# A change to a kernel

A Trainium2 kernel in raw Bass for eight cores. Each change is traced through the code before it is run; then its result is given, and at the end why.

## The inputs

From the reference program:

~~~python
D_MODEL = 2048
BATCH = 1
SEQ = 16384
DEPTH = 1
DEC_BATCH = 4
DEC_SEQ = 2048
PAST_LEN = 128
ATTN_WIDTH = D_MODEL // 2
HEAD_DIM = 64
N_HEADS = ATTN_WIDTH // HEAD_DIM
POOL_WIDTH = D_MODEL - ATTN_WIDTH
POOL_WINDOWS = (2, 4, 8, 16)
N_POOL_GROUPS = len(POOL_WINDOWS)
POOL_GROUP = POOL_WIDTH // N_POOL_GROUPS
DILATED_PATTERNS = ((128, 1), (512, 4), (2048, 16))
D_FF = 4 * D_MODEL
IN_WIDTH = 3 * ATTN_WIDTH + POOL_WIDTH
EPS = 1e-6
NEG = -1e30
kernel_name = "hybrid_dilated_attn_multiscale_pool_encoder"
def setup_inputs(seed: int = 0) -> dict:
    key = jax.random.key(seed)
    ks = jax.random.split(key, 11)
    f32 = jnp.float32
    x_prompt = jax.random.normal(ks[0], (BATCH, SEQ, D_MODEL), f32)
    x_sample = jax.random.normal(ks[1], (DEC_BATCH, DEC_SEQ, D_MODEL), f32)
    ln1_g = 1.0 + 0.02 * jax.random.normal(ks[2], (DEPTH, D_MODEL), f32)
    w_in = jax.random.normal(ks[3], (DEPTH, D_MODEL, IN_WIDTH), f32) * D_MODEL ** -0.5
    pool_w = jax.random.normal(ks[4], (DEPTH, N_POOL_GROUPS, POOL_GROUP, POOL_GROUP), f32) * POOL_GROUP ** -0.5
    pool_scale = 1.0 + 0.1 * jax.random.normal(ks[5], (DEPTH, POOL_WIDTH), f32)
    w_out = jax.random.normal(ks[6], (DEPTH, D_MODEL, D_MODEL), f32) * D_MODEL ** -0.5
    ln2_g = 1.0 + 0.02 * jax.random.normal(ks[7], (DEPTH, D_MODEL), f32)
    w1 = jax.random.normal(ks[8], (DEPTH, D_MODEL, D_FF), f32) * D_MODEL ** -0.5
    w2 = jax.random.normal(ks[9], (DEPTH, D_FF, D_MODEL), f32) * D_FF ** -0.5
    final_g = 1.0 + 0.02 * jax.random.normal(ks[10], (D_MODEL,), f32)
    return {"x_prompt": x_prompt, "x_sample": x_sample, "ln1_g": ln1_g, "w_in": w_in,
            "pool_w": pool_w, "pool_scale": pool_scale, "w_out": w_out, "ln2_g": ln2_g,
            "w1": w1, "w2": w2, "final_g": final_g}
~~~

## The kernel

This version passes the check below. Parts that the changes do not touch are left out, as marked.

~~~python
import contextlib
import numpy as np
import concourse.bass as bass
import concourse.mybir as mybir
from concourse.bass_utils import run_bass_kernel_spmd
F32 = mybir.dt.float32
BF16 = mybir.dt.bfloat16
U8 = mybir.dt.uint8
AF = mybir.ActivationFunctionType
ALU = mybir.AluOpType
D = 2048
DFF = 8192
EPS = 1e-6
NCORES = 8
KB = 1024
NREG = 7168
SEQ = [2, 3, 4, 5, 6, 7, 0, 1, 8, 9]
UNIT_ROW = (0, 1024, 4096)
HOME = {0: 0, 1: 1024, 2: 2048, 3: 5120, 4: 6144}
ROW_R2, ROW_L3 = 3072, 4096
NSTEP = 96
NSTEPS = 3 * NSTEP
LAG = 3
NPAIR = 24
KINDS = (16, 1, 4)
def step_of(i):
    u, r = divmod(i, NSTEP)
    hp, st = divmod(r, 12)
    return u, hp, st, KINDS[st % 3], st // 3
WEIGHT = {"K": 8, "Q": 8, "V": 8, "U": 8, "OP": 8, "F1": 8, "F2": 8, "MX": 2, "UH": 2, "S2": 2, "SF": 2}
# ... lines 31 to 34 left out
    for ev in dense:
# ... lines 36 to 45 left out
    def keys(s, following):
        for m in range(8):
            evs.extend([("K", s, m, 0), ("K", s, m, 1)])
            if m == 3:
                evs.extend([("S", s), ("R", s)])
                if s == 9:
                    evs.append(("SH",))
            if m % 2 == 1 and following and (s or m in (3, 5)):
                evs.append(("X", s + 1, m // 2 if s else (m + 1) // 2))
    def values(s, following):
        for j in range(4):
            for n in range(2):
                evs.extend([("V", s, j, n, 0), ("V", s, j, n, 1)])
            if following:
                evs.append(("X", s + 1, j))
    def queries(u):
        for m in range(8):
            for half in range(2):
                evs.extend([("Q", u, m, half, 0), ("Q", u, m, half, 1)])
# ... lines 65 to 79 left out
def stage_pooling():
    evs, pool = [("UH", m) for m in range(8)], []
    for G in range(12):
        u, g = divmod(G, 4)
        tiles = [(0, 0), (1, 0), (0, 1), (1, 1)] if u and not g else [(0, 0), (0, 1), (1, 0), (1, 1)]
        for n, (mm, half) in enumerate(tiles):
            while pool and pool[0][1] <= 2 * G + mm - 2:
                evs.append(pool.pop(0))
            for p in range(2):
                evs.append(("U", u, 2 * g + mm, half, p))
                if pool:
                    evs.append(pool.pop(0))
            mixing = ("MX", G - 2, 1, n) if n < 2 else ("MX", G - 1, 0, n - 2)
            if mixing[1] >= 0:
                while any(po[1] <= 2 * mixing[1] + 1 for po in pool):
# ... lines 95 to 101 left out
def stage_unit(u):
    a, last = [], None
    for m in range(16):
        for half in range(2):
            a.append(("OP", u, m, half, 0))
            if last:
                a.append(("SQ1", u) + last)
            a.append(("OP", u, m, half, 1))
            last = (m, half)
            if u == 0 and m in (2, 3):
                a.append(("MX", 11, m - 2, half))
    a.append(("SQ1", u) + last)
    fn = [("FN", u - 1, m, half) for m in range(16) for half in range(2)] if u else []
    for hf in range(2):
        for f in range(32):
            for half in range(2):
                a += [("F1", u, 32 * hf + f, half, 0), ("F1", u, 32 * hf + f, half, 1)]
                if fn and f >= 8 and not hf:
                    a.append(fn.pop(0))
            if not hf and f == 5:
                a += [("S2", u, 0), ("S2", u, 1)]
        last = None
        for m in range(16):
            for half in range(2):
                for p in range(4):
                    a.append(("F2", u, hf, m, half, p))
                    if p == 1 and hf and last:
                        a.append(("SQ2", u) + last)
                last = (m, half)
        if hf:
            a += [("SQ2", u) + last, ("SF", u, 0), ("SF", u, 1)]
    return a
PRE = 4
def program_order():
    p1 = stage_projection()
    pb, pool = stage_pooling()
    out = p1 + pb[:16] + spread(pb[16:], 0, NSTEP, 4)
    at = NSTEP
    for k in range(PRE):
        out.append(("AT", at + k))
        if k < 2:
            out.append(("MX", 10, 1, k))
        out += pool[2 * k:2 * k + 2]
    out += pool[2 * PRE:]
    at += PRE
    for u in range(3):
        d = stage_unit(u)
        end = (u + 2) * NSTEP + LAG if u < 2 else at
        if end > at:
            out += spread(d[:-50], at, end, 2) + d[-50:]
            at = end
        else:
            out += d
    return out, len(p1)
ORDER, P1_LEN = program_order()
SPLIT = {"K": 2, "Q": 2, "V": 2, "U": 2, "OP": 2, "F1": 2, "F2": 4}
ON_ACT = ("V", "S", "R", "SH", "MX", "F1", "S2", "SF")
ON_DVE = ("K", "Q", "UH", "U", "OP", "F2")
def group_of(ev):
    return ev[:-1] if ev[0] in SPLIT else ev
def count_groups():
    no, bk, before, evicted = {}, {}, {}, {}
    turn = {}
    n = {"act": 0, "dve": 0}
    for pos, ev in enumerate(ORDER):
        if ev[0] not in ON_ACT and ev[0] not in ON_DVE:
            continue
        g = group_of(ev)
        if g not in no:
            no[g] = len(no)
            bk[g] = no[g] % 8 if pos < P1_LEN else 6 + no[g] % 2
            before[g] = turn.get(bk[g])
            e = "act" if ev[0] in ON_ACT else "dve"
            n[e] += 1
            evicted[g] = (e, n[e])
            turn[bk[g]] = evicted[g]
        if pos < P1_LEN:
            end1 = (len(no), dict(n))
    return no, bk, before, evicted, end1
NO, BANK, BEFORE, EVICTED, END1 = count_groups()
def count_x():
    uses = {}
    for pos, ev in enumerate(ORDER):
        g = group_of(ev)
        if ev[0] in ("OP", "F2", "FN") and g not in uses:
            uses[g] = len(uses)
    return uses
NXB = 5
XUSE = count_x()
def count_w():
    tiles, first, last = {}, {}, {}
    for pos, ev in enumerate(ORDER):
        keys = []
        if ev[0] == "OP":
            keys = [("WO", ev[1], ev[2])]
        elif ev[0] == "F1":
            keys = [("W1", ev[1], ev[2])]
        elif ev[0] == "F2":
            keys = [("W2", ev[1], ev[2], ev[3], c) for c in range(2)]
        for k in keys:
            if k not in tiles:
                tiles[k] = len(tiles)
            last[tiles[k]] = NO[group_of(ev)] + 1
    return tiles, last
NWR = 6
WNO, WLAST = count_w()
WLIST = list(WNO)
def k_stores(s):
    return sum(2 if t in (4, 5) else 1 for t in range(s))
def v_copies(s, j):
    per = (0, 0, 1, 1, 1, 1, 2, 2, 0, 0)
    return sum(4 * per[t] for t in range(s)) + per[s] * j
def sums_of(t):
    return 8 * (t // 8) + max(t % 8, 1)
def v_stores(vt):
    return sum(1 for t in range(vt % 2, vt, 2) if t // 4 not in (6, 7))
class Engine:
    def __init__(self, e):
        self.e, self.seen = e, {}
    def wait_ge(self, s, v):
        if v > 0 and self.seen.get(s.name, 0) < v:
            self.seen[s.name] = v
            self.e.wait_ge(s, v)
def build_program():
    nc = bass.Bass("TRN2", target_bir_lowering=False)
    def din(name, shape, dt=F32):
        return nc.dram_tensor(name, list(shape), dt, kind="ExternalInput").ap()
    def dsc(name, shape, dt):
        return nc.dram_tensor(name, list(shape), dt).ap()
# ... lines 231 to 244 left out
    y = nc.dram_tensor("y", [3, 16, 2, 128, 512], F32, kind="ExternalOutput").ap()
    KT = dsc("KT", [8, 128, NREG], BF16)
    VA = dsc("VA", [NREG, 2048], BF16)
    QT = dsc("QT", [3, 8, 128, 1024], BF16)
    HB = dsc("HB", [6, 128, 8192], BF16)
    RRD = dsc("RRD", [6, 128, 512], F32)
    CAT = dsc("CAT", [3, 16, 128, 1024], BF16)
    X1D = dsc("X1D", [3, 16, 2, 128, 512], F32)
    X2D = dsc("X2D", [3, 16, 2, 128, 512], F32)
    WTB = dsc("WTB", [8, 128, 1536], BF16)
    stack = contextlib.ExitStack()
    TOP = 206 * KB + 512
    arena = stack.enter_context(nc.sbuf_tensor("arena", [128, TOP], U8))
    def view(off, shape, dt):
        n = 1
        for v in shape[1:]:
            n *= v
        nbytes = n * (4 if dt == F32 else 2)
        assert off % 4 == 0 and off + nbytes <= TOP, (off, nbytes)
        ap = arena[:, off:off + nbytes].bitcast(dt)
        if len(shape) == 3:
            ap = ap.rearrange("p (a b) -> p a b", b=shape[2])
        elif len(shape) == 4:
            ap = ap.rearrange("p (a b c) -> p a b c", b=shape[2], c=shape[3])
        return ap
    def small(name, shape, dt=F32):
        return stack.enter_context(nc.sbuf_tensor(name, shape, dt))
    def sem(name):
        return stack.enter_context(nc.semaphore(name))
    def sems(name, n):
        return [sem("%s%d" % (name, k)) for k in range(n)]
    g1, g2, gf = small("g1_sb", [128, 16]), small("g2_sb", [128, 16]), small("gf_sb", [128, 16])
    psc, vx, mab = small("psc_sb", [128, 8]), small("vx_sb", [128, 40]), small("mab_sb", [128, 2])
# ... lines 278 to 281 left out
    ps = stack.enter_context(nc.psum_tensor("ps", [128, 4096], F32))
    def bank(b):
        return ps[:, 512 * b:512 * b + 512]
    WQ = view(0, [128, 8, 16, 128], BF16)
# ... lines 286 to 289 left out
    WK = view(64 * KB, [128, 8, 16, 128], BF16)
# ... lines 291 to 296 left out
    WV = view(148 * KB, [128, 2, 16, 512], BF16)
# ... lines 298 to 300 left out
    WU = view(0, [128, 8, 16, 128], BF16)
    hU = [view(32 * KB + 16 * KB * k, [128, 16, 512], BF16) for k in range(3)]
    UTW = 1040
    ut = [view(80 * KB + 4160 * k, [128, UTW], F32) for k in range(2)]
    sa = view(80 * KB + 8320, [128, UTW], F32)
    xh = view(96 * KB, [128, 16, 48], F32)
# ... lines 307 to 313 left out
    mxs = [view(138 * KB + 2 * KB * k, [128, 1024], BF16) for k in range(2)]
    rrU = [view((134, 142)[k] * KB, [128, 2, 512], F32) for k in range(2)]
    uh = view(93 * KB, [128, 8, 48], F32)
    R = [view(32 * KB * k, [128, 16, 1024], BF16) for k in range(3)]
# ... lines 318 to 331 left out
    wt = [view(o + 3 * KB * k, [128, 1536], BF16) for k in range(2)]; o += 6 * KB
    NPT = 4
    pt = [view(o + 2 * KB * k, [128, 1024], BF16) for k in range(NPT)]; o += 2 * KB * NPT
    rc = view(o, [128, 1024], F32); o += 4 * KB
    aost = view(o, [128, 1024], BF16); o += 2 * KB
    assert o <= TOP, o
    def xk(m, half):
        n = 2 * m + half
        base = 32 * KB * ((2 + 2) % 3) if n < 16 else 150 * KB
        return view(base + 2 * KB * (n % 16), [128, 512], F32)
    c_ld = sems("c_ld", 6)
    c_one = sem("c_one")
    c_wtb = sem("c_wtb")
    wk_ld, wq_ld, wu_ld = sems("wk_ld", 8), sems("wq_ld", 8), sem("wu_ld")
    wv_ld = sems("wv_ld", 2)
    x_ld = sems("x_ld", 2)
    sq_rdy, h_rdy, acc_op = sem("sq_rdy"), sem("h_rdy"), sem("acc_op")
    dn = sem("dn")
    ev_act, ev_dve = sem("ev_act"), sem("ev_dve")
    ln_rdy = sem("ln_rdy")
    rr_rdy, rv_rdy = sem("rr_rdy"), sem("rv_rdy")
    k_st, kd_rdy, kd_st = sem("k_st"), sem("kd_rdy"), sems("kd_st", 2)
    ka_st, va_st = sems("ka_st", 2), sem("va_st")
    q_st = sems("q_st", 4)
    v1_rdy, v_st, vd_rdy, vd_st = sem("v1_rdy"), sems("v_st", 2), sem("vd_rdy"), sems("vd_st", 2)
    hb_st, rr_st = sems("hb_st", 2), sems("rr_st", 2)
    xh_ld, sqh_rdy, acch_op, hh_rdy, rh_rdy = [sem(n) for n in ("xh_ld", "sqh_rdy", "acch_op", "hh_rdy", "rh_rdy")]
    hu_ld, ru_ld = sems("hu_ld", 3), sems("ru_ld", 2)
    ed_ld = sem("ed_ld")
    pw_ld = sem("pw_ld")
    uh_cp, pl_d, pl_p = sem("uh_cp"), sem("pl_d"), sem("pl_p")
    mx_st = sems("mx_st", 2)
    k_ld, q_ld, wt_ld = sems("k_ld", 2), sems("q_ld", 2), sems("wt_ld", 2)
    v1_ld, v4_ld, v16_ld = sems("v1_ld", 4), sems("v4_ld", 4), sems("v16_ld", 2)
    sc_full, ex_rdy, pr_rdy, pv_done = [sem(n) for n in ("sc_full", "ex_rdy", "pr_rdy", "pv_done")]
    rc_rdy, o_rdy = sem("rc_rdy"), sem("o_rdy")
    ao_st = sem("ao_st")
    z_set = sem("z_set")
    cat_ld = sems("cat_ld", 4)
    w_ld = sems("w_ld", NWR)
    xb_ld, xb_st = sems("xb_ld", NXB), sems("xb_st", NXB)
    s2_rdy, h2_rdy = sem("s2_rdy"), sem("h2_rdy")
    as_op, r2_rdy = sem("as_op"), sem("r2_rdy")
    a_rdy = sem("a_rdy")
    xa_rdy = sem("xa_rdy")
    sf_rdy, af_op, rf_rdy = sem("sf_rdy"), sem("af_op"), sem("rf_rdy")
    y_rdy, yk_st = sem("y_rdy"), sem("yk_st")
    def evicted(q, g):
        e, n = EVICTED[g]
        q.wait_ge(ev_act if e == "act" else ev_dve, n)
    def end_of_projection(q):
        q.wait_ge(dn, END1[0])
        q.wait_ge(ev_act, END1[1]["act"])
        q.wait_ge(ev_dve, END1[1]["dve"])
    def free_h(s):
        if s in (2, 4):
            return NO["Q", s // 2, 7, 1] + 1
        return NO["V", s, 3, 1] + 1
    XST, per_slot = {}, [0] * NXB
    for g, k in XUSE.items():
        if not (g[0] == "F2" and g[1] == 2 and g[2] == 1):
            per_slot[k % NXB] += 1
        XST[k] = per_slot[k % NXB]
    XLIST, XLAST = list(XUSE), per_slot
    F2NO = {}
    for g in XUSE:
        if g[0] == "F2":
            F2NO[g] = len(F2NO)
    OPNO = {}
    for g in XUSE:
        if g[0] == "OP":
            OPNO[g] = len(OPNO)
    F1NO = {}
    for g in NO:
        if g[0] == "F1":
            F1NO[g] = len(F1NO)
    FNNO = {}
    for g in XUSE:
        if g[0] == "FN":
            FNNO[g] = len(FNNO)
    SQNO, SQFREE = {}, []
    nas = naf = 0
    for g in XUSE:
        if g[0] == "OP" and g[2] > 0:
            nas += 1
            SQNO[g] = len(SQFREE)
            SQFREE.append((0, nas))
        elif g[0] == "F2" and g[2] == 1 and g[3] > 0:
            naf += 1
            SQNO[g] = len(SQFREE)
            SQFREE.append((1, naf))
    def sq_free(q, n):
        if n >= 2:
            which, count = SQFREE[n - 2]
            q.wait_ge(af_op if which else as_op, count)
    def aT(u, f, half):
        f %= 32
        reg = R[u % 3] if f < 16 else R[(u + 1) % 3]
        return reg[:, f % 16, 512 * half:512 * half + 512]
    def acc_bank(hl, c2):
        return bank(2 + 2 * hl + c2)
    def score_ops(i):
        u, hp, st, d, part = step_of(i)
        K, Q = kt[hp % 2], qt[hp % 2]
        Q16 = Q.rearrange("p h (c i) -> p h c i", i=64)
        ops = []
        if d == 1:
            for v in (2 * part, 2 * part + 1):
                S = bank(v % 2).rearrange("p (h c i) -> p h c i", h=2, i=16)
# ... lines 441 to 445 left out
        elif d == 4:
            c = part
            Qr = Q[:, :, (c % 2) * 512:(c % 2) * 512 + 512].rearrange("p h (r w i) -> p w h r i", w=2, i=64)[:, c // 2]
            def keys(k):
                b = 768 + 512 * k + c
                return K[:, b:b + 509:4]
            S = bank(0).rearrange("p (h r i) -> p h r i", h=2, i=64)
            ops.append((keys(2), Qr[:, :, :, 32:64], S[:, :, :, 0:32]))
            ops.append((keys(0), Qr[:, :, :, 0:32], S[:, :, :, 32:64]))
            ops.append((keys(1), Qr, bank(1).rearrange("p (h r i) -> p h r i", h=2, i=64)))
        else:
            for ci in range(4):
                c = 2 * part + ci % 2 + 8 * (ci // 2)
                q0 = (c % 2) * 512 + (c // 2) * 64
                ops.append((K[:, c:c + 2033:16], Q[:, :, q0:q0 + 64],
                            bank(0)[:, 128 * ci:128 * ci + 128].rearrange("p (h i) -> p h i", h=2)))
            for c2 in range(2):
                c = 2 * part + c2
                two = Q16.rearrange("p h (b a c) i -> p h b a c i", b=2, a=2)[:, :, c2, :, part, :]
                ops.append((K[:, 2048 + c:2048 + c + 1017:8], two,
                            bank(1)[:, 256 * c2:256 * c2 + 256].rearrange("p (h a i) -> p h a i", h=2, a=2)))
        return ops
    def value_ops(i):
        u, hp, st, d, part = step_of(i)
        P = pt[i % NPT]
# ... lines 471 to 504 left out
    def pe_program(e):
# ... lines 506 to 524 left out
        def score(i):
            u, hp, st, d, part = step_of(i)
            n = i // 12
            if i == 0:
                end_of_projection(q)
            q.wait_ge(ex_rdy, i)
            if st == 0:
                q.wait_ge(k_ld[n % 2], 16 * (n // 2 + 1))
                q.wait_ge(q_ld[n % 2], 32 * (n // 2 + 1))
            for keys, queries, out in score_ops(i):
                ins = e.matmul(out, lhsT=keys, rhs=queries, start=True, stop=True, skip_group_check=True)
            ins.then_inc(sc_full, 1)
        def open_bank(g):
            if BEFORE[g] is not None:
                eng, n = BEFORE[g]
                q.wait_ge(ev_act if eng == "act" else ev_dve, n)
            return bank(BANK[g])
        q.wait_ge(c_one, 2)
        for ev in ORDER:
# ... lines 544 to 602 left out
            elif kind == "MX":
                G, dtl, half = ev[1:4]
                q.wait_ge(pw_ld, 16)
                q.wait_ge(pl_p, 2 * G + 2)
                for cc in range(2):
                    ins = e.matmul(out, lhsT=pw[:, G % 4, cc, 128 * dtl:128 * dtl + 128],
# ... lines 609 to 620 left out
            elif kind == "F1":
# ... lines 622 to 624 left out
                for kc in range(8 * part, 8 * part + 8):
                    if f == 0:
                        q.wait_ge(h2_rdy, OPNO["OP", u, kc, half] + 1)
                    ins = e.matmul(out, lhsT=wr[t % NWR][:, kc, :],
                                   rhs=R[(u + 2) % 3][:, kc, 512 * half:512 * half + 512],
# ... lines 630 to 634 left out
            elif kind == "F2":
# ... lines 636 to 639 left out
                for k in range(8 * part, 8 * part + 8):
                    if m == 0:
                        q.wait_ge(a_rdy, F1NO["F1", u, 32 * hf + k, half] + 1)
                    ins = e.matmul(out, lhsT=wr[t % NWR][:, k % 16, :], rhs=aT(u, k, half),
                                   start=(k == 0), stop=(k == 31))
            elif kind == "SF":
                u, half = ev[1:3]
                q.wait_ge(af_op, 30 * (u + 1))
# ... lines 648 to 650 left out
    def act_program(e):
        q = Engine(e)
        def reciprocals(n):
            q.wait_ge(pv_done, 12 * n + 12)
            for hl in range(2):
                if n:
                    q.wait_ge(o_rdy, 2 * (n - 1) + hl + 1)
                r = rc[64 * hl:64 * hl + 64, :]
                e.activation(out=r, in_=ps[64:128, 1024 + 1024 * hl:2048 + 1024 * hl],
                             func=AF.Ln).then_inc(ln_rdy, 1)
                q.wait_ge(ln_rdy, 2 * n + hl + 1)
                e.activation(out=r, in_=r, func=AF.Exp, scale=-1.0).then_inc(rc_rdy, 1)
        q.wait_ge(c_one, 3)
        for ev in ORDER:
# ... lines 665 to 668 left out
            if kind == "X":
                n = 4 * ev[1] + ev[2]
                q.wait_ge(x_ld[n % 2], 16 * (n // 2 + 1))
                for k in range(2):
                    t = 2 * n + k
                    if t >= 2:
                        q.wait_ge(acc_op, sums_of(t - 2))
                    e.activation(out=sqx[k], in_=xc[n % 2][:, 2 * k:2 * k + 2, :], func=AF.Square).then_inc(sq_rdy, 1)
            elif kind == "XH":
                q.wait_ge(xh_ld, 16)
                e.activation(out=sqh, in_=xh, func=AF.Square).then_inc(sqh_rdy, 1)
            elif kind == "AT":
                i = ev[1]
                if i < NSTEPS:
                    q.wait_ge(sc_full, i + 1)
                    if i >= NPT:
                        q.wait_ge(pv_done, i - NPT + 1)
                    e.activation(out=pt[i % NPT], in_=ps[:, 0:1024], func=AF.Exp,
                                 scale=0.125).then_inc(ex_rdy, 1)
                if i >= LAG and (i - LAG) % 12 == 11:
                    reciprocals((i - LAG) // 12)
            elif kind == "S":
                q.wait_ge(dn, NO[g] + 1)
                e.activation(out=lnrow, in_=bank(BANK[g]), func=AF.Ln, scale=1.0 / D,
                             bias=epsc[0:128, 0:1]).then_inc(ev_act, 1)
            elif kind == "R":
                s = ev[1]
                q.wait_ge(dn, NO[g] + 1)
                e.activation(out=lnr, in_=bank(BANK[g])[:, 0:4], func=AF.Ln, scale=1.0 / D,
                             bias=epsc[0:128, 0:1]).then_inc(ev_act, 1)
                evicted(q, ("S", s))
                if s >= 2:
                    evicted(q, ("Q", s // 2 - 1, 7, 1) if s - 2 < 6 else ("K", s - 2, 7))
                    if s - 2 < 6:
                        q.wait_ge(rr_st[s % 2], 16 * ((s - 2) // 2 + 1))
                e.activation(out=rrow[s % 2], in_=lnrow, func=AF.Exp, scale=-0.5).then_inc(rr_rdy, 1)
                evicted(q, g)
                e.activation(out=rv[:, 4 * s:4 * s + 4], in_=lnr, func=AF.Exp, scale=-0.5).then_inc(rv_rdy, 1)
            elif kind == "V":
                s, j, n = ev[1:4]
                vt = 4 * s + j
                q.wait_ge(dn, NO[g] + 1)
                if n == 0:
                    q.wait_ge(k_st, 16 * 2)
                    q.wait_ge(rv_rdy, s + 1)
                    q.wait_ge(v_st[vt % 2], 16 * v_stores(vt))
                    if vt >= 2:
                        q.wait_ge(vd_rdy, v_copies((vt - 1) // 4, (vt - 1) % 4))
                e.activation(out=vst[vt % 2][:, 8 * n:8 * n + 8, 0:64],
                             in_=bank(BANK[g]).rearrange("p (a b) -> p a b", b=64), func=AF.Copy,
                             scale=rv[:, vt:vt + 1]).then_inc(ev_act, 1)
            elif kind == "SH":
                q.wait_ge(dn, NO[g] + 1)
                e.activation(out=acch, in_=bank(BANK[g])[:, 0:48], func=AF.Ln, scale=1.0 / D,
                             bias=epsc[0:128, 0:1]).then_inc(ev_act, 1)
                evicted(q, g)
                e.activation(out=rh, in_=acch, func=AF.Exp, scale=-0.5).then_inc(rh_rdy, 1)
            elif kind == "MX":
                G, dtl, half = ev[1:4]
                mo = 2 * G + dtl
                q.wait_ge(dn, NO[g] + 1)
                if half == 0:
                    end_of_projection(q)
                    q.wait_ge(c_ld[3], 16)
                    q.wait_ge(mx_st[mo % 2], 16 * (mo // 2))
                e.activation(out=mxs[mo % 2][:, 512 * half:512 * half + 512], in_=bank(BANK[g]), func=AF.Copy,
                             scale=psc[:, mo % 8:mo % 8 + 1]).then_inc(ev_act, 1)
            elif kind == "SQ1":
                u, m, half = ev[1:4]
                g = ("OP", u, m, half)
                x = xb[XUSE[g] % NXB]
                evicted(q, g)
                if m == 0:
                    q.wait_ge(c_ld[1], 16)
                    if u:
                        evicted(q, ("F2", u - 1, 1, 15, 1))
                    e.activation(out=accs[half], in_=x, func=AF.Square).then_inc(s2_rdy, 1)
                else:
                    n = SQNO[g]
                    sq_free(q, n)
                    e.activation(out=sq[n % 2], in_=x, func=AF.Square).then_inc(s2_rdy, 1)
                if u == 0 and m == 8:
                    q.wait_ge(pl_p, 24)
                e.activation(out=R[(u + 2) % 3][:, m, 512 * half:512 * half + 512], in_=x, func=AF.Copy,
                             scale=g2[:, m:m + 1]).then_inc(h2_rdy, 1)
                e.dma_start(out=X1D[u, m, half], in_=x).then_inc(xb_st[XUSE[g] % NXB], 16)
            elif kind == "SQ2":
                u, m, half = ev[1:4]
                g = ("F2", u, 1, m, half)
                x = xk(m, half) if u == 2 else xb[XUSE[g] % NXB]
                q.wait_ge(xa_rdy, F2NO[g] + 1)
                if m == 0:
                    q.wait_ge(y_rdy, 32 * u)
                    e.activation(out=accf[half], in_=x, func=AF.Square).then_inc(sf_rdy, 1)
                else:
                    n = SQNO[g]
                    sq_free(q, n)
                    e.activation(out=sq[n % 2], in_=x, func=AF.Square).then_inc(sf_rdy, 1)
                if u < 2:
                    e.dma_start(out=X2D[u, m, half], in_=x).then_inc(xb_st[XUSE[g] % NXB], 16)
            elif kind == "F1":
                n = F1NO[g]
                q.wait_ge(dn, NO[g] + 1)
                if n >= 2:
                    q.wait_ge(a_rdy, n - 1)
                else:
                    q.wait_ge(mx_st[0], 16 * 12)
                    q.wait_ge(mx_st[1], 16 * 12)
                e.activation(out=rl[n % 2], in_=bank(BANK[g]), func=AF.Relu).then_inc(ev_act, 1)
            elif kind in ("S2", "SF"):
                u, half = ev[1:3]
                buf = accs[half] if kind == "S2" else accf[half]
                q.wait_ge(dn, NO[g] + 1)
                e.activation(out=buf, in_=bank(BANK[g]), func=AF.Ln, scale=1.0 / D,
                             bias=epsc[0:128, 0:1]).then_inc(ev_act, 1)
                evicted(q, g)
                if kind == "S2":
                    e.activation(out=buf, in_=buf, func=AF.Exp, scale=-1.0).then_inc(r2_rdy, 1)
                else:
                    e.activation(out=buf, in_=buf, func=AF.Exp, scale=-0.5).then_inc(rf_rdy, 1)
    def dve_program(e):
        q = Engine(e)
        adds = 0
        def normalise(n):
            if n:
                q.wait_ge(ao_st, 16 * n)
            for hl in range(2):
                q.wait_ge(rc_rdy, 2 * n + hl + 1)
                o = aost[64 * hl:64 * hl + 64, :].rearrange("p (i c b) -> p i c b", c=8, b=2)
                acc_hl = ps[0:64, 1024 + 1024 * hl:2048 + 1024 * hl]
                r = rc[64 * hl:64 * hl + 64, :]
                e.tensor_tensor(out=o, in0=acc_hl.rearrange("p (b c i) -> p i c b", b=2, i=64),
                                in1=r.rearrange("p (b c i) -> p i c b", b=2, i=64), op=ALU.mult).then_inc(o_rdy, 1)
        q.wait_ge(c_ld[0], 16)
        for ev in ORDER:
# ... lines 804 to 807 left out
            if kind == "X":
# ... lines 809 to 815 left out
                for k in range(4):
                    ins = e.tensor_scalar(out=hh_p[s % 2][:, 4 * c + k, :], in0=xc[n % 2][:, k, :],
                                          scalar1=g1[:, 4 * c + k:4 * c + k + 1], scalar2=None, op0=ALU.mult)
                ins.then_inc(h_rdy, 1)
                for k in range(2):
# ... lines 821 to 831 left out
            elif kind == "K":
# ... lines 833 to 835 left out
                if m == 0 and s >= 2:
                    q.wait_ge(k_st, 16 * k_stores(s))
                e.tensor_tensor(out=kst[s][:, m, :], in0=bank(BANK[g]), in1=rrow[s % 2], op=ALU.mult).then_inc(ev_dve, 1)
                if m % 2 and s in (2, 3, 6, 7):
                    n = 4 * (s - 2 if s < 4 else s - 4) + m // 2
                    q.wait_ge(kd_st[n % 2], 16 * min(n // 2, 4))
                    q.wait_ge(ka_st[n % 2], 16 * (n // 2 - 4))
                    q.wait_ge(c_ld[5], 16)
                    evicted(q, g)
                    col = 0 if s < 4 else 1
                    e.tensor_scalar(out=kdup[n % 2], in0=kst[s][:, m - 1:m + 1, :], scalar1=mab[:, col:col + 1],
                                    scalar2=None, op0=ALU.mult).then_inc(kd_rdy, 1)
            elif kind == "Q":
                u, m, half = ev[1:4]
# ... lines 850 to 854 left out
                o = qst[n % 4].rearrange("p (b c i) -> p b c i", c=8, i=64)[:, :, :, 32 * half:32 * half + 32]
                e.tensor_tensor(out=o, in0=bank(BANK[g]).rearrange("p (i c b) -> p b c i", c=8, b=2),
                                in1=rrow[half].rearrange("p (i c b) -> p b c i", c=8, b=2),
                                op=ALU.mult).then_inc(ev_dve, 1)
            elif kind == "V" and ev[3] == 0:
                vt = 4 * ev[1] + ev[2]
# ... lines 861 to 866 left out
                e.tensor_scalar(out=vst[vt % 2][:, :, 64:128], in0=ones_b[:].unsqueeze(1).to_broadcast([128, 16, 64]),
                                scalar1=vx[:, vt:vt + 1], scalar2=None, op0=ALU.mult).then_inc(v1_rdy, 1)
            elif kind == "V":
                s, j = ev[1:3]
                vt = 4 * s + j
                copies = v_copies(s, j + 1) - v_copies(s, j)
                if copies:
                    evicted(q, g)
                    q.wait_ge(v1_rdy, vt + 1)
                for k in range(copies):
                    n = v_copies(s, j) + k
                    if n % 2 == 0:
                        q.wait_ge(vd_st[0], 16 * (n // 2))
                    else:
                        q.wait_ge(vd_st[1], 16 * min(n // 2, 8))
                        q.wait_ge(va_st, 16 * (n // 2 - 8))
                    e.tensor_scalar(out=vdup[n % 2], in0=vst[vt % 2].rearrange("p a b -> p (a b)"),
                                    scalar1=mab[:, k:k + 1], scalar2=None, op0=ALU.mult).then_inc(vd_rdy, 1)
            elif kind == "XH":
                q.wait_ge(xh_ld, 16)
                for kc in range(16):
                    ins = e.tensor_scalar(out=hh[:, kc, :], in0=xh[:, kc, :], scalar1=g1[:, kc:kc + 1],
                                          scalar2=None, op0=ALU.mult)
                ins.then_inc(hh_rdy, 1)
            elif kind == "UH":
                q.wait_ge(dn, NO[g] + 1)
                q.wait_ge(rh_rdy, 1)
                e.tensor_tensor(out=uh[:, ev[1], :], in0=bank(BANK[g])[:, 0:48], in1=rh,
                                op=ALU.mult).then_inc(ev_dve, 1)
            elif kind == "U":
                u, m, half = ev[1:4]
                n = 8 * u + m
                t = ut[n % 2]
                q.wait_ge(dn, NO[g] + 1)
                q.wait_ge(ru_ld[u % 2], 16 * (u // 2 + 1))
                if half == 0 and n >= 2:
                    q.wait_ge(pl_p, n - 1)
                e.tensor_tensor(out=t[:, 8 + 512 * half:520 + 512 * half], in0=bank(BANK[g]), in1=rrU[u % 2][:, half, :],
                                op=ALU.mult).then_inc(ev_dve, 1)
                if half == 0:
                    evicted(q, ("UH", m))
                    e.tensor_copy(out=t[:, 0:8], in_=uh[:, m, 16 * u:16 * u + 8]).then_inc(uh_cp, 1)
                    e.tensor_copy(out=t[:, 1032:1040], in_=uh[:, m, 16 * u + 8:16 * u + 16]).then_inc(uh_cp, 1)
            elif kind == "PO":
                n, lvl = ev[1:3]
                u, m = divmod(n, 8)
                t, G, w = ut[n % 2], n // 2, 2 << (m // 2)
                if lvl == 0:
                    q.wait_ge(uh_cp, 2 * n + 2)
                    evicted(q, ("U", u, m, 1))
                    q.wait_ge(pl_p, n)
                else:
                    q.wait_ge(pl_d, adds)
                if lvl <= m // 2:
                    src = sa if lvl else t
                    wide = UTW + 1 - (2 << lvl)
                    e.tensor_tensor(out=sa[:, 0:wide], in0=src[:, 0:wide], in1=src[:, 1 << lvl:wide + (1 << lvl)],
                                    op=ALU.add).then_inc(pl_d, 1)
                    adds += 1
                else:
                    q.wait_ge(ed_ld, 16)
                    mean = sa[:, 8 - w // 2:1032 - w // 2]
                    for k, cols in enumerate((mean[:, 0:8], mean[:, 1016:1024])):
                        e.tensor_tensor(out=cols, in0=cols, in1=edge[:, G, 8 * k:8 * k + 8], op=ALU.mult).then_inc(pl_d, 1)
                        adds += 1
                    q.wait_ge(pl_d, adds)
                    if n >= 4:
                        q.wait_ge(dn, NO["MX", (n - 4) // 2, 1, 1] + 1)
                    e.scalar_tensor_tensor(out=pooled[n % 4], in0=mean, scalar=1.0 / w, in1=t[:, 8:1032],
                                           op0=ALU.mult, op1=ALU.subtract).then_inc(pl_p, 1)
            elif kind == "AT":
                i = ev[1]
                if i < NSTEPS:
                    u, hp, st, d, part = step_of(i)
                    n = i // 12
                    q.wait_ge(wt_ld[n % 2], 16 * (n // 2 + 1))
                    q.wait_ge(ex_rdy, i + 1)
                    p = pt[i % NPT].rearrange("p (a b c) -> p a b c", a=2, c=512 if d < 16 else 256)
                    if d == 16:
                        w = wt[n % 2][:, 1024:1536].rearrange("p (a c) -> p a c", a=2).unsqueeze(2)
                        w = w.to_broadcast([128, 2, 2, 256])
                    else:
                        lo = 0 if d == 1 else 512
                        w = wt[n % 2][:, lo:lo + 512].unsqueeze(1).to_broadcast([128, 2, 512])
                        p = p[:, :, 0, :]
                    e.tensor_tensor(out=p, in0=p, in1=w, op=ALU.mult).then_inc(pr_rdy, 1)
                if i >= LAG and (i - LAG) % 12 == 11:
                    normalise((i - LAG) // 12)
            elif kind == "OP":
                k = XUSE[g]
                q.wait_ge(dn, NO[g] + 1)
                q.wait_ge(xb_ld[k % NXB], 16 * (k // NXB + 1))
                e.tensor_tensor(out=xb[k % NXB], in0=bank(BANK[g]), in1=xb[k % NXB], op=ALU.add).then_inc(ev_dve, 1)
            elif kind == "F2":
                u, hf, m, half = ev[1:5]
                n = F2NO[g]
                q.wait_ge(dn, NO[g] + 1)
                q.wait_ge(r2_rdy, 2 * u + half + 1)
                if n >= 2:
                    q.wait_ge(xa_rdy, n - 1)
                e.tensor_tensor(out=tt[n % 2], in0=bank(BANK[g]), in1=accs[half], op=ALU.mult).then_inc(ev_dve, 1)
            elif kind == "FN":
                u, m, half = ev[1:4]
# ... lines 970 to 973 left out
                e.scalar_tensor_tensor(out=xb[k % NXB], in0=xb[k % NXB], scalar=gf[:, m:m + 1], in1=accf[half],
                                       op0=ALU.mult, op1=ALU.mult).then_inc(y_rdy, 1)
        q.wait_ge(xa_rdy, len(F2NO))
        q.wait_ge(sf_rdy, 96)
        for m in range(16):
            for half in range(2):
                q.wait_ge(rf_rdy, 5 + half)
                x = xk(m, half)
                e.scalar_tensor_tensor(out=x, in0=x, scalar=gf[:, m:m + 1], in1=accf[half],
                                       op0=ALU.mult, op1=ALU.mult).then_inc(y_rdy, 1)
    def pool_program(e):
        q = Engine(e)
        tiles = 0
        def weight_tile(t):
            if t >= NWR:
                q.wait_ge(dn, WLAST[t - NWR])
            key = WLIST[t]
            if key[0] == "WO":
                src = wo_d[key[2]]
            elif key[0] == "W1":
                src = w1_d[key[2]]
            else:
                src = w2_d[key[2], key[3], key[4]]
            e.dma_start(out=wr[t % NWR], in_=src.rearrange("p (a b) -> p a b", b=128)).then_inc(w_ld[t % NWR], 16)
        def add_keys(n):
            s, k = n // 4 + 4, n % 4
            q.wait_ge(kd_rdy, n + 1)
            q.wait_ge(kd_st[0], 16 * 4)
            q.wait_ge(kd_st[1], 16 * 4)
            r = ROW_L3 + 512 * (s - 6)
            e.dma_start(out=KT[2 * k:2 * k + 2, :, r:r + 512].rearrange("m p r -> p m r"), in_=kdup[n % 2],
                        accum_op=ALU.add).then_inc(ka_st[n % 2], 16)
        def add_values(vt):
            s, j = vt // 4, vt % 4
            n = v_copies(s, j) + 1
            q.wait_ge(vd_rdy, n + 1)
            q.wait_ge(vd_st[0], 16 * 4)
            q.wait_ge(vd_st[1], 16 * 4)
            r = ROW_L3 + 512 * (s - 6) + 128 * j
            e.dma_start(out=VA[r:r + 128, :], in_=vdup[n % 2], accum_op=ALU.add).then_inc(va_st, 16)
# ... lines 1014 to 1020 left out
        for ev in ORDER:
# ... lines 1022 to 1070 left out
            elif kind == "SQ1" and ev[2] > 0:
                u, m, half = ev[1:4]
                g = ("OP", u, m, half)
                n = 30 * u + 2 * (m - 1) + half
                q.wait_ge(s2_rdy, OPNO[g] + 1)
                q.wait_ge(as_op, n - 1)
                e.tensor_tensor(out=accs[half], in0=accs[half], in1=sq[SQNO[g] % 2], op=ALU.add).then_inc(as_op, 1)
            elif kind == "SQ2" and ev[2] > 0:
# ... lines 1079 to 1081 left out
                q.wait_ge(af_op, n - 1)
                e.tensor_tensor(out=accf[half], in0=accf[half], in1=sq[SQNO["F2", u, 1, m, half] % 2],
                                op=ALU.add).then_inc(af_op, 1)
            elif kind == "F1" and whole:
                u, f, half = ev[1:4]
                n = F1NO[g]
                evicted(q, g)
                if f == 0 and half == 0:
                    q.wait_ge(dn, NO["U", 2, 7, 1] + 1)
                if f % 32 == 0 and (u or f):
                    before = ("F2", u, 0, 15, 1) if f else ("F2", u - 1, 1, 15, 1)
                    q.wait_ge(dn, NO[before] + 1)
                if f % 32 == 16:
                    q.wait_ge(dn, NO["OP", u, 15, 1] + 1)
                e.tensor_tensor(out=aT(u, f, half), in0=rl[n % 2], in1=rl[n % 2], op=ALU.mult).then_inc(a_rdy, 1)
            elif kind == "F2" and whole:
                u, hf, m, half = ev[1:5]
                k, n = XUSE[g], F2NO[g]
                evicted(q, g)
                q.wait_ge(xb_ld[k % NXB], 16 * (k // NXB + 1))
                o = xb[k % NXB]
                if u == 2 and hf == 1:
                    o = xk(m, half)
                    q.wait_ge(pv_done, NSTEPS)
                    q.wait_ge(ao_st, 16 * 24)
                    q.wait_ge(dn, NO["F1", 2, 63, 1] + 1)
                e.tensor_tensor(out=o, in0=xb[k % NXB], in1=tt[n % 2], op=ALU.add).then_inc(xa_rdy, 1)
            while whole and g in NO and tiles >= NWR and tiles < len(WLIST) and WLAST[tiles - NWR] <= NO[g] + 1:
                weight_tile(tiles)
                tiles += 1
    def sp_program(e):
        q = Engine(e)
        def x_chunk(n):
            if n >= 2:
                q.wait_ge(h_rdy, n - 1)
                q.wait_ge(sq_rdy, 2 * (n - 1))
            if n == 4:
                q.wait_ge(wk_ld[4], 16)
            c = n % 4
            e.dma_start(out=xc[n % 2], in_=xt_d[n // 4][:, 4 * c:4 * c + 4, :]).then_inc(x_ld[n % 2], 16)
        def store_keys(s):
            evicted(q, ("K", s, 7))
            rows = [HOME[SEQ[s] // 2] + 512 * (s % 2)]
            if s in (4, 5):
                rows.append(ROW_R2 + 512 * (s % 2))
            for r in rows:
                e.dma_start(out=KT[:, :, r:r + 512].rearrange("m p r -> p m r"), in_=kst[s]).then_inc(k_st, 16)
        def store_masked_keys(n):
            k, r = n % 4, ROW_L3 + 512 * (n // 4)
            q.wait_ge(kd_rdy, n + 1)
            e.dma_start(out=KT[2 * k:2 * k + 2, :, r:r + 512].rearrange("m p r -> p m r"),
                        in_=kdup[n % 2]).then_inc(kd_st[n % 2], 16)
        def store_values(vt):
            s, j = vt // 4, vt % 4
            evicted(q, ("V", s, j, 1))
            q.wait_ge(v1_rdy, vt + 1)
            if s not in (6, 7):
                r = HOME[SEQ[s] // 2] + 512 * (s % 2) + 128 * j
                e.dma_start(out=VA[r:r + 128, :],
                            in_=vst[vt % 2].rearrange("p a b -> p (a b)")).then_inc(v_st[vt % 2], 16)
            if 2 <= s < 8:
                n = v_copies(s, j)
                r = (0, ROW_L3, ROW_R2, 0)[s // 2] + 512 * (s % 2) + 128 * j
                q.wait_ge(vd_rdy, n + 1)
                e.dma_start(out=VA[r:r + 128, :], in_=vdup[n % 2]).then_inc(vd_st[n % 2], 16)
        def store_queries(n):
            q.wait_ge(ev_dve, EVICTED["Q", n // 8, n % 8, 1][1])
            e.dma_start(out=QT[n // 8, n % 8], in_=qst[n % 4]).then_inc(q_st[n % 4], 16)
        def load_h(t):
            if t >= 3:
                q.wait_ge(dn, NO["U", (t - 3) // 2, 7, (t - 3) % 2] + 1)
            q.wait_ge(hb_st[t % 2], 16 * 3)
            e.dma_start(out=hU[t % 3], in_=HB[t].rearrange("p (a b) -> p a b", b=512)).then_inc(hu_ld[t % 3], 16)
        def load_rows(u):
            if u == 2:
                evicted(q, ("U", 0, 7, 1))
            q.wait_ge(rr_st[0], 16 * 3)
            q.wait_ge(rr_st[1], 16 * 3)
            e.dma_start(out=rrU[u % 2], in_=RRD[2 * u:2 * u + 2].rearrange("a p t -> p a t")).then_inc(ru_ld[u % 2], 16)
        def store_mixed(mo):
            evicted(q, ("MX", mo // 2, mo % 2, 1))
            e.dma_start(out=CAT[mo // 8, 8 + mo % 8], in_=mxs[mo % 2]).then_inc(mx_st[mo % 2], 16)
        def load_pair(n):
            u, hp = divmod(n, 8)
            R0 = UNIT_ROW[u]
            if n >= 2:
                q.wait_ge(sc_full, 12 * (n - 1))
                q.wait_ge(pr_rdy, 12 * (n - 1))
            e.dma_start(out=kt[n % 2], in_=KT[hp, :, R0:R0 + 3072]).then_inc(k_ld[n % 2], 16)
            q.wait_ge(z_set, 2)
            for hl in range(2):
                r = slice(64 * hl, 64 * hl + 64)
                e.dma_start(out=qt[n % 2][r, hl, :], in_=QT[u, hp, r, :]).then_inc(q_ld[n % 2], 16)
            e.dma_start(out=wt[n % 2], in_=WTB[hp]).then_inc(wt_ld[n % 2], 16)
        def load_v1(n, part):
            u, hp = divmod(n, 8)
            if n:
                q.wait_ge(pv_done, 12 * (n - 1) + 3 * part + 2)
            b = UNIT_ROW[u] + 960 + 256 * part
            vc = slice(256 * hp, 256 * hp + 256)
            e.dma_start(out=v1[:, 2 * part:2 * part + 2, :],
                        in_=VA[b:b + 256, vc].rearrange("(v p) c -> p v c", p=128)).then_inc(v1_ld[part], 16)
            if part == 0:
                e.dma_start(out=v1[:, 8, :], in_=VA[b + 1024:b + 1152, vc]).then_inc(v1_ld[0], 16)
        def load_v4(n, part):
            u, hp = divmod(n, 8)
            if n:
                q.wait_ge(pv_done, 12 * (n - 1) + 3 * part + 3)
            b = UNIT_ROW[u] + 768
            vc = slice(256 * hp, 256 * hp + 256)
            e.dma_start(out=v4[:, part], in_=VA[b:b + 1536, vc].rearrange("(k p r) c -> r p k c", p=128, r=4)[part]
                        ).then_inc(v4_ld[part], 16)
# ... lines 1194 to 1207 left out
        def store_heads(n):
            q.wait_ge(o_rdy, 2 * n + 2)
            e.dma_start(out=CAT[n // 8, n % 8], in_=aost).then_inc(ao_st, 16)
        def load_cat(u, quarter):
            if u:
                q.wait_ge(dn, NO["F1", u - 1, 63, 1] + 1)
            elif quarter < 2:
                q.wait_ge(dn, NO["U", 2, 7, 0] + 1)
# ... lines 1216 to 1226 left out
        def load_x(k):
            if k >= len(XLIST):
                return
            g = XLIST[k]
            if k >= NXB:
                b = XLIST[k - NXB]
                if b[0] == "F2" and b[1] == 2 and b[2] == 1:
                    q.wait_ge(xa_rdy, F2NO[b] + 1)
                else:
                    q.wait_ge(xb_st[k % NXB], 16 * XST[k - NXB])
                if b[0] == "OP":
                    q.wait_ge(h2_rdy, OPNO[b] + 1)
                elif b[0] == "F2" and b[2] == 1 and b[1] < 2:
                    q.wait_ge(sf_rdy, 32 * b[1] + 2 * b[3] + b[4] + 1)
            if g[0] == "OP":
                u, m, half = g[1:4]
                src = xt_d[2 * u + half][:, m, :]
# ... lines 1244 to 1254 left out
        def store_x(k):
            g = XLIST[k]
            if g[0] == "OP" or g[0] == "F2" and g[2] == 1:
                return
            elif g[0] == "F2":
                q.wait_ge(xa_rdy, F2NO[g] + 1)
                dst = X1D[g[1], g[3], g[4]]
            else:
                q.wait_ge(y_rdy, FNNO[g] + 1)
                dst = y[g[1], g[2], g[3]]
            e.dma_start(out=dst, in_=xb[k % NXB]).then_inc(xb_st[k % NXB], 16)
# ... lines 1266 to 1274 left out
        for ev in ORDER:
# ... lines 1276 to 1373 left out
            elif kind == "MX" and ev[3] == 1:
# ... lines 1375 to 1377 left out
                if mixed == 22:
                    q.wait_ge(dn, NO["MX", 10, 1, 1] + 1)
                    for k in range(3):
                        load_x(k)
# ... lines 1382 to 1437 left out
        def _(e):
            pe_program(e)
        @block.scalar
        def _(e):
            act_program(e)
        @block.vector
        def _(e):
            dve_program(e)
        @block.gpsimd
        def _(e):
            pool_program(e)
        @block.sync
        def _(e):
            sp_program(e)
# ... lines 1452 to 1475 left out
def _edge(pos, T):
    out = np.zeros((4, len(pos)), dtype=np.float32)
    for g, w in enumerate((2, 4, 8, 16)):
        out[g] = w / (np.clip(pos + w // 2, 0, T) - np.clip(pos - w // 2, 0, T)).astype(np.float32)
    return out
def _rows(x, lo, hi):
    T = x.shape[0]
    out, ok = np.zeros((hi - lo, D), dtype=np.float32), np.zeros(hi - lo, dtype=np.float32)
    a, b = max(lo, 0), min(hi, T)
    if b > a:
        out[a - lo:b - lo] = x[a:b]
        ok[a - lo:b - lo] = 1.0
    return out, ok
_NC_CACHE = {}
# ... lines 1490 to 1496 left out
    def by_columns(w):
        n = w.shape[1] // 128
        return f(w.reshape(16, 128, n, 128).transpose(2, 1, 0, 3).reshape(n, 128, 2048))
    def channels(v, n):
        return f(f(v).reshape(n, 128).T)
# ... lines 1502 to 1555 left out
~~~

## The check

Each version is built for the chip and then run in the instruction-level simulator with its race detector on. The run must end, and the outputs must be finite and agree with the reference within bounds. A version can fail by a data race, a semaphore race, a deadlock, NaN or inf, wrong values, a read of memory that it has not written, or a refusal by the build. The simulator fills memory that was never written with NaN and refuses most reads of bytes that still belong to an earlier tile. The race detector takes semaphore waits and drains, with what follows from them, as order. Queue order serves between TensorE's matmuls and transposes, except in the row-tile case below; on another engine it does not order a compute instruction's write after an earlier compute instruction's read, whatever the distance. It also counts as data races, when nothing orders them, two engines on one PSUM bank and 32-partition quadrant, reads included; two matmuls from different row tiles of one tiling mode into one bank and quadrant; and two Pool instructions in which different Q7 cores both read or both write the same 16 partitions, the cores being counted from each operand's start partition. A wait on an engine's compute instruction covers its earlier compute instructions. Most reads of SBUF or PSUM bytes last written under another tensor's name are refused, padding included.

## Change 1, to the kernel above

~~~diff
--- before.py
+++ after.py
@@ -155,8 +155,8 @@
     return out, len(p1)
 ORDER, P1_LEN = program_order()
 SPLIT = {"K": 2, "Q": 2, "V": 2, "U": 2, "OP": 2, "F1": 2, "F2": 4}
-ON_ACT = ("V", "S", "R", "SH", "MX", "F1", "S2", "SF")
-ON_DVE = ("K", "Q", "UH", "U", "OP", "F2")
+ON_ACT = ("V", "S", "R", "SH", "U", "MX", "F1", "S2", "SF")
+ON_DVE = ("K", "Q", "UH", "OP", "F2")
 def group_of(ev):
     return ev[:-1] if ev[0] in SPLIT else ev
 def count_groups():
@@ -359,7 +359,7 @@
     hu_ld, ru_ld = sems("hu_ld", 3), sems("ru_ld", 2)
     ed_ld = sem("ed_ld")
     pw_ld = sem("pw_ld")
-    uh_cp, pl_d, pl_p = sem("uh_cp"), sem("pl_d"), sem("pl_p")
+    uh_cp, us_rdy, pl_d, pl_p = sem("uh_cp"), sem("us_rdy"), sem("pl_d"), sem("pl_p")
     mx_st = sems("mx_st", 2)
     k_ld, q_ld, wt_ld = sems("k_ld", 2), sems("q_ld", 2), sems("wt_ld", 2)
     v1_ld, v4_ld, v16_ld = sems("v1_ld", 4), sems("v4_ld", 4), sems("v16_ld", 2)
@@ -723,6 +723,16 @@
                              bias=epsc[0:128, 0:1]).then_inc(ev_act, 1)
                 evicted(q, g)
                 e.activation(out=rh, in_=acch, func=AF.Exp, scale=-0.5).then_inc(rh_rdy, 1)
+            elif kind == "U":
+                u, m, half = ev[1:4]
+                n = 8 * u + m
+                q.wait_ge(dn, NO[g] + 1)
+                if half == 0:
+                    end_of_projection(q)
+                    if n >= 2:
+                        q.wait_ge(pl_p, n - 1)
+                e.activation(out=ut[n % 2][:, 8 + 512 * half:520 + 512 * half], in_=bank(BANK[g]),
+                             func=AF.Copy).then_inc(ev_act, 1)
             elif kind == "MX":
                 G, dtl, half = ev[1:4]
                 mo = 2 * G + dtl
@@ -897,14 +907,14 @@
                 u, m, half = ev[1:4]
                 n = 8 * u + m
                 t = ut[n % 2]
-                q.wait_ge(dn, NO[g] + 1)
+                evicted(q, g)
                 q.wait_ge(ru_ld[u % 2], 16 * (u // 2 + 1))
-                if half == 0 and n >= 2:
-                    q.wait_ge(pl_p, n - 1)
-                e.tensor_tensor(out=t[:, 8 + 512 * half:520 + 512 * half], in0=bank(BANK[g]), in1=rrU[u % 2][:, half, :],
-                                op=ALU.mult).then_inc(ev_dve, 1)
+                cols = t[:, 8 + 512 * half:520 + 512 * half]
+                e.tensor_tensor(out=cols, in0=cols, in1=rrU[u % 2][:, half, :], op=ALU.mult).then_inc(us_rdy, 1)
                 if half == 0:
                     evicted(q, ("UH", m))
+                    if n >= 2:
+                        q.wait_ge(pl_p, n - 1)
                     e.tensor_copy(out=t[:, 0:8], in_=uh[:, m, 16 * u:16 * u + 8]).then_inc(uh_cp, 1)
                     e.tensor_copy(out=t[:, 1032:1040], in_=uh[:, m, 16 * u + 8:16 * u + 16]).then_inc(uh_cp, 1)
             elif kind == "PO":
@@ -913,7 +923,7 @@
                 t, G, w = ut[n % 2], n // 2, 2 << (m // 2)
                 if lvl == 0:
                     q.wait_ge(uh_cp, 2 * n + 2)
-                    evicted(q, ("U", u, m, 1))
+                    q.wait_ge(us_rdy, 2 * n + 2)
                     q.wait_ge(pl_p, n)
                 else:
                     q.wait_ge(pl_d, adds)
@@ -1154,7 +1164,7 @@
             e.dma_start(out=hU[t % 3], in_=HB[t].rearrange("p (a b) -> p a b", b=512)).then_inc(hu_ld[t % 3], 16)
         def load_rows(u):
             if u == 2:
-                evicted(q, ("U", 0, 7, 1))
+                q.wait_ge(us_rdy, 16)
             q.wait_ge(rr_st[0], 16 * 3)
             q.wait_ge(rr_st[1], 16 * 3)
             e.dma_start(out=rrU[u % 2], in_=RRD[2 * u:2 * u + 2].rearrange("a p t -> p a t")).then_inc(ru_ld[u % 2], 16)
~~~

### Trace

1. Diff in order.
 - `ON_ACT`/`ON_DVE`: "U" groups move, so `EVICTED["U",...]` and the `BEFORE` entries of banks 6 and 7 that follow a U group name ACT.
 - New semaphore `us_rdy`.
 - New ACT branch "U": waits `dn`, `end_of_projection`, `pl_p`; copies bank 6 or 7 into `ut[n % 2]`, 512 fp32 columns; increments `ev_act`.
 - DVE "U": waits `evicted(q, g)` and `ru_ld`, multiplies `cols` in place by `rrU`, increments `us_rdy`; the `pl_p` wait moves in front of the two halo copies.
 - DVE "PO" level 0: `evicted(q, ("U", u, m, 1))` becomes `us_rdy` >= 2n+2.
 - SP `load_rows(2)`: `evicted(q, ("U", 0, 7, 1))` becomes `us_rdy` >= 16.

2. Are the `ev_act` numbers still the order in which ACT increments? `count_groups` numbers a group at its first part; ACT acts once per group. In `stage_pooling`, only `pool` items are printed between part 0 and part 1 of one U tile, and `spread` adds AT events. Neither kind is in `ON_ACT`, and each ACT branch for V, S, R, SH, U, MX, F1, S2, SF increments `ev_act` once. The header of the ACT loop (lines 665-668) is left out. On the printed lines the count agrees, and `g` = ("U", u, m, half) is the key used.

3. PSUM. PE's `open_bank` waits on the `BEFORE` pair, now `ev_act` where the bank's previous group is a U group. ACT waits `dn` >= `NO[g] + 1` before its read, so PE's write and ACT's read of the bank are ordered both ways. DVE no longer touches that bank for U. ACT reading PSUM as fp32 and writing fp32 SBUF is legal, and an all-fp32 SBUF `tensor_tensor` is legal on DVE.

4. Can ACT overwrite `ut` too early? For n=0 and n=1 there is no `pl_p` wait, but `end_of_projection` covers the PE, ACT and DVE work that used 80 KB onward (`WK` spans 64 to 96 KB). Whether any left-out view with a pending DMA lies there cannot be read. For n=2, ACT waits `pl_p` >= 1, the final op of PO 0, which was the last reader of `ut[0]`; for n=23, `pl_p` >= 22. Half 1 follows half 0 of the same n on ACT, and its columns 520 to 1031 were freed by the same wait. DVE's multiply runs only after `evicted(q, g)`, and ACT's write of the other half is disjoint. The halo copies carry their own `pl_p` wait, since DVE queue order does not serve a write after a read. This reuse is ordered.

5. Deadlock? ACT at U(n, 0) now waits for DVE's PO n-2. `while pool and pool[0][1] <= 2 * G + mm - 2` emits all of PO n-2 ahead of U n in `ORDER` (2G+mm equals n). PO n-2 needs U n-2, earlier still on ACT. DVE at U waits for the same event on ACT. Every printed wait points backwards in `ORDER`, so no cycle appears.

6. `load_rows(2)`: unit 0 has 16 U tiles, all ahead of unit 1's, and `us_rdy` is raised once per tile. A value of 16 therefore means all reads of `rrU[0]` are done. That one closes.

7. PO level 0: does `us_rdy` >= 2n+2 cover both halves of tile n? It depends on the tile order. `tiles = [(0, 0), (1, 0), (0, 1), (1, 1)] if u and not g else [(0, 0), (0, 1), (1, 0), (1, 1)]`.
 - n=0 (u=0): U(0,0) gives 1, U(0,1) gives 2; the wait is 2. Covered.
 - n=10 (u=1, g=1): normal order, halves give 21 and 22; the wait is 22. Covered.
 - n=8 (u=1, g=0): unit 0 leaves 16. The order is U(8,0) 17, U(9,0) 18, U(8,1) 19, U(9,1) 20. The wait is 18, which is met by U(9,0). U(8,1) needs 19.
 - n=9: the wait is 20, covered.
 - n=16 (u=2, g=0): the wait is 34, while U(16,1) is the 35th. Short by one again.
 The removed `evicted(q, ("U", u, m, 1))` named the exact group and was right in any order.

8. Does something else order U(8,1)'s multiply before PO(8,0)'s read? PO(8,0) reads `t[:, 0:1039]` and `t[:, 1:1040]`, including columns 520 to 1031 that U(8,1) writes. Both run on DVE. The Trainium skill (VectorE: DVE Perf Modes) says that the drain after an op does not make a same-engine read-after-write safe, and that it needs a semaphore. The other waits at PO(8,0):
 - `uh_cp` >= 18: raised by U(8,0)'s copies, before U(8,1).
 - `pl_p` >= 8: PO 7. At the second tile, mm=1, the while loop flushes every PO with index <= 7 ahead of U(9,0), which is ahead of U(8,1). It covers nothing later.
 - U(9,1), if between, waits for ACT's copy and `ru_ld`. ACT's half-1 copy waits only on `dn`, and PE's bank wait is on ACT.
 None of these includes value 19.

9. Could an AT between them close it through other engines? DVE's AT raises `pr_rdy` after U(8,1), and a later DVE AT waits `ex_rdy`. ACT's AT i waits `pv_done` >= i-3, so the loop back to DVE takes about four AT events. The pooling list, less its first 16 events, is spread over 96 AT steps; 90 U parts of weight 8 are most of it, so roughly one U part falls per AT. PO 8 is queued in left-out lines 95-101, at the earliest after U(8,1) and popped after U(9,1)'s first part, or at the latest printed pattern early in G=5. That is about one to three AT events, fewer than the loop needs. If the left-out lines delayed PO 8 further, the chain might close, but `while any(po[1] <= 2 * mixing[1] + 1 ...)` and the pop after every part suggest prompt emission.

10. Remaining: PO level 1 and above read `sa` under `pl_d`. The final op reads `t[:, 8:1032]` after `pl_d` waits; those cover the level-0 add, queued after U(8,1), so only the level-0 read is exposed. NaN is not expected, since ACT's copy already filled those columns.

11. Weighing: banks, reuse of `ut`, `rrU` and the event order close. The count 2n+2 fails for n=8 and n=16, where the halves are not adjacent. The level-0 add then reads the second half of `ut[0]` with no wait on the multiply that writes it, on every schedule. The forecast is a data race on `ut[0]`, reported at PO 8. The reservation is the unseen emission point of PO 8.

Verdict before the run: it fails with a data race (chance of passing: 10 in 100).

### Result

The version failed with a data race.

~~~text
RaceCondition: Single-core race (core 0)
READ(arena) without proper synchronization with prior op WRITE(arena) which is DVE instruction #598, but this READ is only synchronized with DVE instructions through #597.
Prior Instruction I-29776 : DVE TensorTensor out=[dt.float32@arena_set+21000:[[52864, 128], [1, 512]]] in=[dt.float32@arena_set+21000:[[52864, 128], [1, 512]], dt.float32@arena_set+36864:[[52864, 128], [1, 512]]] op=AluOpType.mult  update:S[us_rdy]++1
Current Instruction I-29785 : DVE TensorTensor out=[dt.float32@arena_set+22560:[[52864, 128], [1, 1039]]] in=[dt.float32@arena_set+20480:[[52864, 128], [1, 1039]], dt.float32@arena_set+20481:[[52864, 128], [1, 1039]]] op=AluOpType.add  update:S[pl_d]++1
~~~

## Trying a fix

Step 7 found it: I-29776, DVE #598, is U(8,1)'s multiply, the 19th `us_rdy` count; I-29785 is PO 8's level-0 add, covered through #597, U(9,0). The repair must wait for 19, and for 35 at n=16; the wait in `load_rows` stands.

~~~diff
--- before.py
+++ after.py
@@ -924,5 +924,5 @@
                 if lvl == 0:
                     q.wait_ge(uh_cp, 2 * n + 2)
-                    q.wait_ge(us_rdy, 2 * n + 2)
+                    q.wait_ge(us_rdy, 2 * n + (3 if u and m == 0 else 2))
                     q.wait_ge(pl_p, n)
                 else:
~~~

The counts become 19 and 35, exactly the second halves of tiles 8 and 16, while every other tile keeps its right count. Both multiplies come before their adds on DVE, so no deadlock follows. What remains is `rrU[0]`: its last reads no longer hold back PE's bank reuse, so a later load over those bytes, whose layout is left out, could race. The chance is good, with that reservation. Chance of passing: 77 in 100.

The patched version passed the check.

The run confirms the one-line patch; it was not run on a chip. It cures both short waits and adds no excess order: ACT still drains the banks and nothing is given up. The literal 3 still depends on the order of `tiles`. The doubt about `rrU[0]` produced no report. In the cause, "#597, U(9,0)" is false if it means that tile's multiply: its two `e.tensor_copy` instructions come between it and #598. No other printed place needs mending.

## Why change 1 failed

The deciding rule is the check's: a read must be synchronized with its writer through waits or drains, with what follows from them, and on DVE the queue alone does not supply that. Before the change, `evicted(q, ("U", u, m, 1))` named the exact tile, in any order of `tiles`.

The Trainium skill (VectorE: DVE Perf Modes) adds that one intervening DVE op removed the staleness it measured. What stands between the two instructions is not printed, so harm on the chip is unclear.

The trace in hindsight. The forecast was right, and step 7 decided it. Recounted, its 34 against 35 for n=16, the 1039 columns in step 8 and the `i-3` in step 9 also hold.

Step 9 leaned on a guess about left-out scheduling ("about one to three AT events"), and steps 2 and 4 flagged left-out lines. The result settles the doubt of step 11, "the unseen emission point of PO 8": nothing ordered the pair. The places that steps 3 to 6 closed carry over unchanged into the patched version, which passed.

To carry over. When a wait on a named event is replaced by a count on a new semaphore, list the increments in the order in which the loop emits them, and test the formula at every branch that permutes that order, not only on the regular trips.
